# A change to a kernel

A Trainium2 kernel in Tile. Each change is traced through the code before it is run; then its result is given, and at the end why.

## The inputs

From the reference program:

~~~python
D_MODEL = 2048
BATCH = 1
SEQ = 256
DEPTH = 2
GRID_W = 64
HEAD_DIM = 128
ROPE_THETA = 500000.0
ROPE_DIM = HEAD_DIM // 4
NORM_EPS = 1e-6
NA_HEADS = 8
NA_KH_MAX = 8
NA_KW = 16
SW_Q_HEADS = 8
SW_KV_HEADS = 2
SW_WINDOW = 128
SW_BLOCK = 128
DIFF_HEADS = 8
Q_BLOCK = 128
MEM_LEN = 256
MEM_HEADS = 4
D_FF = 4 * D_MODEL
NA_W = NA_HEADS * HEAD_DIM
SW_QW = SW_Q_HEADS * HEAD_DIM
SW_KVW = SW_KV_HEADS * HEAD_DIM
EVEN_IN = 3 * NA_W + SW_QW + 2 * SW_KVW
EVEN_OUT = NA_W + SW_QW
DIFF_W = DIFF_HEADS * 2 * HEAD_DIM
ODD_IN = 3 * DIFF_W
MEM_W = MEM_HEADS * HEAD_DIM
N_EVEN = (DEPTH + 1) // 2
N_ODD = DEPTH // 2
kernel_name = "hybrid_natten_swa_diffattn_encoder"
_drawn_inputs = setup_inputs
def setup_inputs(seed: int = 0) -> dict:
    key = jax.random.key(seed)
    ks = jax.random.split(key, 32)
    f32 = jnp.float32
    def w(k, shape, fan_in):
        return jax.random.normal(k, shape, f32) * fan_in ** -0.5
    def gain(k, shape):
        return 1.0 + 0.05 * jax.random.normal(k, shape, f32)
    return {
        "x": jax.random.normal(ks[0], (BATCH, SEQ, D_MODEL), f32),
        "mem": jax.random.normal(ks[1], (BATCH, MEM_LEN, D_MODEL), f32),
        "even_w_in": w(ks[2], (N_EVEN, D_MODEL, EVEN_IN), D_MODEL),
        "even_w_out": w(ks[3], (N_EVEN, EVEN_OUT, D_MODEL), EVEN_OUT),
        "na_rpb": 0.5 * jax.random.normal(ks[4], (N_EVEN, NA_HEADS, 2 * NA_KH_MAX - 1, 2 * NA_KW - 1), f32),
        "sw_sinks": jax.random.normal(ks[5], (N_EVEN, SW_Q_HEADS), f32),
        "odd_w_in": w(ks[6], (N_ODD, D_MODEL, ODD_IN), D_MODEL),
        "odd_w_out": w(ks[7], (N_ODD, DIFF_W, D_MODEL), DIFF_W),
        "diff_lam_q1": 0.1 * jax.random.normal(ks[8], (N_ODD, HEAD_DIM), f32),
        "diff_lam_k1": 0.1 * jax.random.normal(ks[9], (N_ODD, HEAD_DIM), f32),
        "diff_lam_q2": 0.1 * jax.random.normal(ks[10], (N_ODD, HEAD_DIM), f32),
        "diff_lam_k2": 0.1 * jax.random.normal(ks[11], (N_ODD, HEAD_DIM), f32),
        "diff_subln_g": gain(ks[12], (N_ODD, 2 * HEAD_DIM)),
        "mix_pre_g": gain(ks[13], (DEPTH, D_MODEL)),
        "mix_post_g": gain(ks[14], (DEPTH, D_MODEL)),
        "mem_norm_g": gain(ks[15], (DEPTH, D_MODEL)),
        "mem_pre_g": gain(ks[16], (DEPTH, D_MODEL)),
        "mem_post_g": gain(ks[17], (DEPTH, D_MODEL)),
        "mem_wq": w(ks[18], (DEPTH, D_MODEL, MEM_W), D_MODEL),
        "mem_wk": w(ks[19], (DEPTH, D_MODEL, MEM_W), D_MODEL),
        "mem_wv": w(ks[20], (DEPTH, D_MODEL, MEM_W), D_MODEL),
        "mem_wo": w(ks[21], (DEPTH, MEM_W, D_MODEL), MEM_W),
        "mlp_pre_g": gain(ks[22], (DEPTH, D_MODEL)),
        "mlp_post_g": gain(ks[23], (DEPTH, D_MODEL)),
        "mlp_w_up": w(ks[24], (DEPTH, D_MODEL, D_FF), D_MODEL),
        "mlp_w_down": w(ks[25], (DEPTH, D_FF, D_MODEL), D_FF),
    }
def setup_inputs(seed=0):
    import zlib
    import numpy as np
    out = dict(_drawn_inputs(seed))
    spreads = {}
    factors = {'sw_sinks': 8.0,
     'diff_lam_q1': 4.38,
     'diff_lam_k1': 5.743,
     'diff_lam_q2': 4.481,
     'diff_lam_k2': 3.695,
     'diff_subln_g': 2.699}
    for name, (base, spread) in spreads.items():
        noise = np.random.default_rng([zlib.crc32(name.encode()), seed]).standard_normal(out[name].shape)
        drawn = base * np.exp(spread * noise) if base else spread * noise
        out[name] = __import__('jax').numpy.asarray(drawn.astype(out[name].dtype))
    for name, factor in factors.items():
        out[name] = (out[name] * factor).astype(out[name].dtype)
    return out
~~~

## The kernel

This version passes the check below.

~~~python
import heapq
import math
from contextlib import ExitStack
import numpy as np
import concourse.bass as bass
import concourse.tile as tile
from concourse import mybir
from concourse._compat import with_exitstack
F32 = mybir.dt.float32
F32R = mybir.dt.float32r
BF16 = mybir.dt.bfloat16
AF = mybir.ActivationFunctionType
ALU = mybir.AluOpType
AX = mybir.AxisListType
P = 128
D = 2048
S = 256
KT = D // P
NT = S // P
NEPS = 1e-6
DH = 128
SCALE = DH ** -0.5
NEG = -1.0e30
GRID_W = 64
NA_KW = 16
NW = 9
NPB = 2
X_SHIFT = 24
NG = 16
D_TR, D_EV, D_ROPE = 8, 3, 8
SW_GAP, SW_T, SW_M = 4, 8, 7
NA_GAP, NA_T, NA_M = 5, 14, 9
ME_GAP, ME_T, ME_M = 5, 9, 12
D_TRS, D_RMS, D_EVM, D_EVU, M_TR, M_GO = 4, 13, 11, 6, 11, 1
A_ROPE, A_NA, M_AT = 10, 1, 8
A_DF, DF_GAP, DF_T, DF_M, DF_O = 6, 5, 7, 4, 8
AHEAD = 4
L_MQ, L_MV, L_UP, L_Q = 6, 5, 8, 6
START = (2, 6, "AAAaABaBabbraBBabababbbab")
G_MIX, G_MEM, G_MLP, G_MN = 0, 2, 4, 6
LAM_INIT = 0.8 - 0.6 * math.exp(-0.3 * 1)
C_COS, C_SIN, C_SWM, C_NAM, C_ID, C_N = 0, 64, 128, 512, 576, 704
def shape_constants():
    inv = np.float32(1.0) / (
        np.float32(500000.0) ** (np.arange(0, 32, 2, dtype=np.float32) / np.float32(32))
    )
    ang = np.arange(S, dtype=np.float32)[:, None] * inv[None, :].astype(np.float32)
    cos, sin = np.cos(ang), np.sin(ang)
    c = np.zeros((P, C_N), np.float32)
    for t in range(NT):
        r = slice(t * P, (t + 1) * P)
        c[:, C_COS + t * 32 : C_COS + t * 32 + 32] = np.concatenate([cos[r], cos[r]], 1)
        c[:, C_SIN + t * 32 : C_SIN + t * 32 + 32] = np.concatenate([-sin[r], sin[r]], 1)
        q = np.arange(t * P, (t + 1) * P)[:, None]
        k = np.arange(S)[None, :]
        c[:, C_SWM + P * (1 - t) : C_SWM + P * (1 - t) + S] = np.where(np.abs(q - k) <= 128, 0.0, NEG)
    j = (np.arange(P) % GRID_W)[:, None]
    st = np.clip(j - NA_KW // 2, 0, GRID_W - NA_KW)
    col = np.arange(GRID_W)[None, :]
    c[:, C_NAM : C_NAM + GRID_W] = np.where((col >= st) & (col < st + NA_KW), 0.0, NEG)
    c[:, C_ID : C_ID + P] = np.eye(P, dtype=np.float32)
    return c
@with_exitstack
def trunk(
    ctx: ExitStack, tc, consts, x, mem, even_w_in, even_w_out, na_rpb, sw_sinks, odd_w_in, odd_w_out,
    diff_lam_q1, diff_lam_k1, diff_lam_q2, diff_lam_k2, diff_subln_g, mix_pre_g, mix_post_g,
    mem_norm_g, mem_pre_g, mem_post_g, mem_wq, mem_wk, mem_wv, mem_wo, mlp_pre_g, mlp_post_g,
    mlp_w_up, mlp_w_down, out,
):
    nc = tc.nc
    V, A, G, PE = nc.vector, nc.scalar, nc.gpsimd, nc.tensor
    keep = ctx.enter_context(tc.tile_pool(name="keep", bufs=1))
    shift = ctx.enter_context(tc.tile_pool(name="shift", bufs=1))
    shift.tile([P, X_SHIFT], F32, name="shift")
    wp = ctx.enter_context(tc.tile_pool(name="wp", bufs=NW))
    rawp = ctx.enter_context(tc.tile_pool(name="rawp", bufs=3))
    gp = ctx.enter_context(tc.tile_pool(name="gp", bufs=1))
    sb = ctx.enter_context(tc.tile_pool(name="sb", bufs=1))
    sm = ctx.enter_context(tc.tile_pool(name="sm", bufs=3))
    dr = ctx.enter_context(tc.tile_pool(name="dr", bufs=1, space=bass.MemoryType.DRAM))
    ps = ctx.enter_context(tc.tile_pool(name="ps", bufs=1, space=bass.MemoryType.PSUM))
    h = keep.tile([P, NT, D], F32, name="h")
    y = keep.tile([P, NT, D], F32, name="y")
    xT = keep.tile([P, KT, 2, NT, P], F32R, name="xT")
    cst = keep.tile([P, C_N], F32, name="cst")
    mhalf = keep.tile([P, 1], F32, name="mhalf")
    sink = keep.tile([P, 8], F32, name="sink")
    gains = keep.tile([P, P], F32, name="gains")
    rsm = keep.tile([P, NT], F32, name="rsm")
    nlam = keep.tile([P, 1], F32, name="nlam")
    ident = cst[:, C_ID : C_ID + P]
    def mm_ps():
        return ps.tile([P, 512], F32, tag="mm", bufs=3, name="mm")
    def tr_ps():
        return ps.tile([P, 512], F32, tag="tr", bufs=2, name="tr")
    def at_ps():
        return ps.tile([P, 512], F32, tag="at", bufs=3, name="at")
    def bcast_row(row, n):
        return bass.AP(tensor=row.tensor, offset=row.offset, ap=[[0, P], [1, n]])
    def gain(row):
        g = gp.tile([P, D], F32, tag="g", name="g")
        nc.sync.dma_start(g, bcast_row(row, D))
        return g
    pe = ctx.enter_context(tc.manual_schedule(engines={mybir.EngineType.PE}))
    class Line:
        def __init__(self):
            self.now, self.q, self.n = 0, [], 0
        def later(self, ticks, fn):
            self.n += 1
            heapq.heappush(self.q, (self.now + ticks, self.n, fn))
        def when(self, ticks, ready, fn):
            def go():
                if ready():
                    fn()
                else:
                    self.later(1, go)
            self.later(ticks, go)
        def tick(self):
            self.now += 1
            while self.q and self.q[0][0] <= self.now:
                heapq.heappop(self.q)[2]()
        def until(self, done):
            while not done():
                self.now, _, fn = heapq.heappop(self.q)
                fn()
    line = Line()
    class Weights:
        def __init__(self):
            self.specs, self.tiles, self.n, self.wait, self.open = [], {}, 0, [], set()
            self.goal, self.live = -1, 0
        def plan_in(self, src, n0, g, spare=(), gate=None):
            a = len(self.specs)
            for kp in range(8):
                tag = spare[kp] if kp < len(spare) else None
                self.specs.append((src, 2 * kp, n0, tag, gate if tag is not None else None, g))
            return a
        def plan_out(self, src, k0):
            a = len(self.specs)
            for n in range(4):
                for kp in range(2):
                    self.specs.append((src, k0 + 2 * kp, n * 512, None, None, None))
            return a
        def load(self, j):
            src, k0, n0, tag, _, g = self.specs[j]
            raw = rawp.tile([P, 2, 512], F32, tag="raw", name="raw")
            nc.sync.dma_start(
                raw, src[k0 * P : (k0 + 2) * P, n0 : n0 + 512].rearrange("(k p) n -> p k n", p=P)
            )
            if tag is None:
                w = wp.tile([P, 2, 2, 512], F32R, tag="w", name="w")
            else:
                w = sb.tile([P, 2, 2, 512], F32R, tag=tag, bufs=1, name="w")
            if g is None:
                A.copy(w[:, 0], raw)
                V.tensor_tensor(w[:, 1], raw, w[:, 0].bitcast(F32), ALU.subtract)
            else:
                for kk in range(2):
                    gk = gains[:, g * KT + k0 + kk : g * KT + k0 + kk + 1]
                    A.activation(w[:, 0, kk], raw[:, kk], AF.Copy, scale=gk)
                    V.scalar_tensor_tensor(
                        w[:, 1, kk], raw[:, kk], gk, w[:, 0, kk].bitcast(F32), ALU.mult, ALU.subtract
                    )
            self.tiles[j] = w
        def pump(self):
            while self.n < min(self.goal + 1, len(self.specs)):
                _, _, _, tag, g, _ = self.specs[self.n]
                if g is None or g in self.open:
                    if tag is None:
                        if self.live == NW:
                            return
                        self.live += 1
                    self.load(self.n)
                else:
                    self.wait.append(self.n)
                self.n += 1
        def upto(self, j):
            self.goal = max(self.goal, j)
            self.pump()
        def free(self, gate):
            self.open.add(gate)
            for j in self.wait:
                self.load(j)
            self.wait = []
        def get(self, j):
            self.upto(j + AHEAD)
            return self.tiles[j]
        def done(self, j):
            if self.specs[j][3] is not None:
                return
            self.live -= 1
            self.pump()
    W = Weights()
    class Issued:
        def __init__(self):
            self.at, self.keep, self.x, self.h = set(), [], {}, [0, 0]
        def wrote(self, tile_, t):
            self.at.add((id(tile_), t))
            self.keep.append(tile_)
        def has(self, *tiles):
            return all((id(a), t) in self.at for a in tiles for t in range(NT))
        def has_x(self, t, n, of_mem):
            return self.x[t, n] == ("mem" if of_mem else self.h[t])
    I = Issued()
    PAIRS = ((0, 0), (0, 1), (1, 0))
    def mm3(pt, lhs, rhs, first, last):
        for i, (a, b) in enumerate(PAIRS):
            PE.matmul(pt, lhs(a), rhs(b), start=first and i == 0, stop=last and i == 2)
    def xT_lhs(kt, t):
        return lambda a: xT[:, kt, a, t, :]
    def in_step(pt, u, kp, t):
        w = W.get(u + kp)
        line.until(lambda: I.has_x(t, kp // 2, W.specs[u + kp][5] >= G_MN))
        for kk in range(2):
            kt = 2 * kp + kk
            mm3(pt, xT_lhs(kt, t), lambda b: w[:, b, kk, :], kt == 0, kt == KT - 1)
            if kk == 1 and t == NT - 1:
                W.done(u + kp)
            line.tick()
    def in_block(u, evac, lag=0, between=None):
        pts = {}
        for i in range(8 + lag):
            for t, kp in enumerate((i, i - lag)):
                if not 0 <= kp < 8:
                    continue
                if kp == 0:
                    pts[t] = mm_ps()
                in_step(pts[t], u, kp, t)
                if kp == 7 and lag:
                    evac(t, pts[t])
                    if between is not None:
                        between(t)
        if not lag:
            for t in range(NT):
                evac(t, pts[t])
    def out_block(u, lt, first, done=None, stagger=False):
        def chunk(t, n):
            pt = mm_ps()
            for kt in range(4):
                w = W.get(u + 2 * n + kt // 2)
                mm3(
                    pt, lambda a: lt[:, a, kt, t * P : (t + 1) * P], lambda b: w[:, b, kt % 2, :],
                    kt == 0, kt == 3,
                )
                if kt % 2 == 1 and t == NT - 1:
                    W.done(u + 2 * n + kt // 2)
                line.tick()
            ysl = y[:, t, n * 512 : (n + 1) * 512]
            if done is not None:
                if first:
                    done(t, n, pt)
                else:
                    V.tensor_tensor(ysl, pt, ysl, ALU.add)
                    done(t, n, ysl)
            elif first:
                A.copy(ysl, pt)
            else:
                V.tensor_tensor(ysl, pt, ysl, ALU.add)
        order = [(t, n) for t in range(NT) for n in range(4)]
        for t, n in order if stagger else sorted(order, key=lambda x: x[1]):
            chunk(t, n)
    def sumsq(dst, src):
        j = sb.tile([P, 512], BF16, tag="junk", bufs=1, name="junk")
        A.activation(j[:, : src.shape[-1]], src, AF.Square, accum_out=dst)
    def inv_sqrt(b):
        r = sm.tile([P, 1], F32, tag="rr", name="rr", bufs=10)
        G.tensor_tensor(r, b, mhalf, ALU.pow)
        return r
    def rstd(ss, n, width):
        b = sm.tile([P, 1], F32, tag="rb", name="rb")
        if n > 1:
            V.tensor_reduce(b, ss[:, 0:n], AX.X, ALU.add)
        else:
            b = ss
        V.tensor_scalar(b, b, 1.0 / width, NEPS, ALU.mult, ALU.add)
        return inv_sqrt(b)
    def split_x(t, n, src):
        a, b = (xT[:, 4 * n : 4 * n + 4, i, t, :] for i in range(2))
        A.copy(a, src)
        V.tensor_tensor(b, src, a.bitcast(F32), ALU.subtract)
    def transposed(t, n):
        pt = tr_ps()
        for i in range(4):
            k = 4 * n + i
            PE.transpose(pt[:, i * P : (i + 1) * P], h[:, t, k * P : (k + 1) * P], ident)
        split_x(t, n, pt.rearrange("p (k c) -> p k c", c=P))
        I.x[t, n] = I.h[t]
    def rms_of_h(t):
        ss = sm.tile([P, 4], F32, tag="ss", name="ss")
        for n in range(4):
            sumsq(ss[:, n : n + 1], h[:, t, n * 512 : (n + 1) * 512])
        return rstd(ss, 4, D)
    class Leave:
        def __init__(self, post, pre, eps=None):
            self.post, self.pre, self.eps = post, pre, eps
            self.ss = [sm.tile([P, 4], F32, tag="ssl", name="ssl") for _ in range(NT)]
            self.part = [sm.tile([P, 1], F32, tag="part", name="part") for _ in range(NT)]
            self.next = [None] * NT
        def __call__(self, t, n, c):
            ss, part = self.ss[t], self.part[t]
            sumsq(ss[:, n : n + 1], c)
            ys = [y[:, t, m * 512 : (m + 1) * 512] for m in range(4)]
            if n == 3 and c.space != bass.MemoryType.PSUM:
                ys[3] = sb.tile([P, 512], F32, tag="p", bufs=NPB, name="y3")
            V.tensor_tensor(ys[n], c, self.post[:, n * 512 : (n + 1) * 512], ALU.mult)
            if n == 2:
                V.tensor_reduce(part, ss[:, 0:3], AX.X, ALU.add)
                e = NEPS if self.eps is None else self.eps[t]
                V.tensor_scalar(part, part, 1.0 / D, e, ALU.mult, ALU.add)
            if n < 3:
                return
            b = sm.tile([P, 1], F32, tag="rb", name="rb")
            V.tensor_scalar(b, ss[:, 3:4], 1.0 / D, part, ALU.mult, ALU.add)
            r = inv_sqrt(b)
            I.h[t] += 1
            for m in range(4):
                sl = slice(m * 512, (m + 1) * 512)
                V.scalar_tensor_tensor(h[:, t, sl], ys[m], r, h[:, t, sl], ALU.mult, ALU.add)
                if self.pre is None:
                    nc.sync.dma_start(out[0, t * P : (t + 1) * P, sl], h[:, t, sl])
                else:
                    line.later(D_TR + D_TRS * m, lambda m=m: transposed(t, m))
            if self.pre is not None:
                line.later(D_TR + D_RMS, lambda: self.next.__setitem__(t, rms_of_h(t)))
    def split_to(hi, lo, src):
        A.copy(hi, src)
        V.tensor_tensor(lo, src, hi.bitcast(F32), ALU.subtract)
    def scaled_split(dst, t, w, src, r):
        A.activation(dst[:, 0, t, :w], src, AF.Copy, scale=r)
        V.scalar_tensor_tensor(
            dst[:, 1, t, :w], src, r, dst[:, 0, t, :w].bitcast(F32), ALU.mult, ALU.subtract
        )
    def rope(tile_, t, nh):
        v = tile_.rearrange("p (h d) -> p h d", d=DH)
        cos = cst[:, C_COS + t * 32 : C_COS + t * 32 + 32].unsqueeze(1).broadcast_to([P, nh, 32])
        sin = cst[:, C_SIN + t * 32 : C_SIN + t * 32 + 32].unsqueeze(1).broadcast_to([P, nh, 32])
        u = sb.tile([P, 4, 32], F32, tag="rope", bufs=1, name="rope")
        V.tensor_tensor(u[:, :nh, 0:16], v[:, :nh, 16:32], sin[:, :, 0:16], ALU.mult)
        V.tensor_tensor(u[:, :nh, 16:32], v[:, :nh, 0:16], sin[:, :, 16:32], ALU.mult)
        V.tensor_tensor(v[:, :nh, 0:32], v[:, :nh, 0:32], cos, ALU.mult)
        V.tensor_tensor(v[:, :nh, 0:32], v[:, :nh, 0:32], u[:, :nh], ALU.add)
    def evac_T(dst, r, q=False, roped=0, width=512, ev=None):
        def f(t, pt):
            rt = r[t]
            assert rt is not None
            if q:
                rt = sm.tile([P, 1], F32, tag="rs", name="rs", bufs=4)
                V.tensor_scalar_mul(rt, r[t], SCALE)
            u = sb.tile([P, 512], F32, tag="q", bufs=2, name="q")
            A.activation(u[:, :width], pt[:, :width], AF.Copy, scale=rt)
            if roped:
                rope(u[:, :width], t, roped)
            def turn():
                tp = tr_ps()
                n = width // P
                for i in range(n):
                    PE.transpose(tp[:, i * P : (i + 1) * P], u[:, i * P : (i + 1) * P], ident)
                d = [dst[:, a, t, 0:n, :].rearrange("p k c -> p (k c)") for a in range(2)]
                split_to(d[0], d[1], tp[:, :width])
                I.wrote(dst, t)
            line.later(D_ROPE + t if roped else (D_EV if ev is None else ev) + t, turn)
        return f
    def evac_V(dst, r):
        def f(t, pt):
            assert r[t] is not None
            scaled_split(dst, t, 512, pt, r[t])
            I.wrote(dst, t)
        return f
    def qT_tile():
        return sb.tile([P, 2, NT, 4, P], F32R, tag="qT", bufs=1, name="qT")
    def kT_tile():
        return sb.tile([P, 2, NT, 4, P], F32R, tag="kT", bufs=1, name="kT")
    def v_tile():
        return sb.tile([P, 2, NT, 512], F32R, tag="v", bufs=1, name="v")
    def lt_tile(tag="lt"):
        return sb.tile([P, 2, 4, S], F32R, tag=tag, bufs=1, name="lt")
    def scores(qT, qh, kT, kh):
        sc = at_ps()
        for t in range(NT):
            mm3(sc[:, t * S : (t + 1) * S], lambda a: qT[:, a, t, qh, :], lambda b: kT[:, b, :, kh, :], True, True)
        return sc
    def softmax(sc, bias=None, snk=None):
        p = sb.tile([P, NT, S], F32, tag="p", bufs=NPB, name="p")
        m = sm.tile([P, NT], F32, tag="m", name="m")
        scv = sc.rearrange("p (t k) -> p t k", t=NT)
        if bias is not None:
            for t in range(NT):
                init = snk if snk is not None else 3.0 * NEG
                V.tensor_tensor_reduce(
                    p[:, t], scv[:, t], bias(t), 1.0, init, ALU.add, ALU.max, m[:, t : t + 1]
                )
        else:
            V.tensor_reduce(m, scv, AX.X, ALU.max)
        nm = sm.tile([P, NT], F32, tag="nm", name="nm")
        V.tensor_scalar_mul(nm, m, -1.0)
        s = sm.tile([P, NT], F32, tag="s", name="s")
        for t in range(NT):
            A.activation(
                p[:, t], (p if bias is not None else scv)[:, t], AF.Exp, bias=nm[:, t : t + 1],
                accum_out=s[:, t : t + 1],
            )
        if snk is not None:
            e = sm.tile([P, NT], F32, tag="e", name="e")
            A.activation(e, nm, AF.Exp, bias=snk)
            V.tensor_tensor(s, s, e, ALU.add)
        r = sm.tile([P, NT], F32, tag="r", name="r")
        V.reciprocal(r, s)
        return p, r
    def p_T(p, tag="pT"):
        pT = sb.tile([P, 2, NT, S], F32R, tag=tag, bufs=2 if tag == "pT" else 1, name="pT")
        tp = at_ps()
        for t in range(NT):
            for kt in range(NT):
                PE.transpose(tp[:, kt * S + t * P : kt * S + (t + 1) * P], p[:, t, kt * P : (kt + 1) * P], ident)
        d = [pT[:, a].rearrange("p k q -> p (k q)") for a in range(2)]
        split_to(d[0], d[1], tp)
        return pT
    class Heads:
        def __init__(self, qT, kT, kh, v, vh, bias=None, snk=None, tags=("pT",) * 4, lag=(5, 7, 3)):
            self.lag = lag
            self.a = (qT, kT, kh, v, vh, bias, snk, tags)
            self.lt, self.n, self.pT = None, 0, [None] * 4
        def probs(self, i):
            qT, kT, kh, v, vh, bias, snk, tags = self.a
            b = bias(i) if bias is not None else None
            sc = scores(qT, i, kT, kh(i))
            p, r = softmax(sc, b, snk(i) if snk is not None else None)
            for t in range(NT):
                V.tensor_scalar_mul(p[:, t], p[:, t], r[:, t : t + 1])
            def turn():
                self.pT[i] = p_T(p, tags[i])
            line.later(self.lag[1], turn)
        def mix(self, i):
            v, vh = self.a[3], self.a[4]
            if self.lt is None:
                self.lt = lt_tile()
            o = at_ps()
            for kt in range(NT):
                mm3(
                    o[:, :S], lambda a: v[:, a, kt, vh(i) * DH : (vh(i) + 1) * DH],
                    lambda b: self.pT[i][:, b, kt, :], kt == 0, kt == NT - 1,
                )
            split_to(self.lt[:, 0, i, :], self.lt[:, 1, i, :], o[:, :S])
            self.n += 1
        def start(self, at, mix=True):
            qT, kT, v = self.a[0], self.a[1], self.a[3]
            for i in range(4):
                line.when(at + self.lag[0] * i, lambda: I.has(qT, kT), lambda i=i: self.probs(i))
                if mix:
                    line.when(
                        at + sum(self.lag[1:]) + self.lag[0] * i,
                        lambda i=i: self.pT[i] is not None and I.has(v), lambda i=i: self.mix(i),
                    )
            return self
        def finish(self):
            line.until(lambda: self.n == 4)
            return self.lt
    V.memset(mhalf, -0.5)
    w_in, w_out, o_in, o_out = even_w_in[0], even_w_out[0], odd_w_in[0], odd_w_out[0]
    U = {"kv": W.plan_in(w_in, 4096, G_MIX)}
    nc.sync.dma_start(ident, consts[:, C_ID : C_ID + P])
    graw = sb.tile([P, P], F32, tag="q", bufs=2, name="graw")
    for i, a in enumerate((mix_pre_g, mem_pre_g, mlp_pre_g, mem_norm_g)):
        nc.sync.dma_start(graw[32 * i : 32 * i + 32, :], a.rearrange("l (k p) -> (l k) p", p=P))
    def load_x(t, eng, ns):
        for n in ns:
            sl = slice(n * 512, (n + 1) * 512)
            eng.dma_start(h[:, t, sl], x[0, t * P : (t + 1) * P, sl])
    load_x(0, nc.scalar, (0, 1))
    gp_ = at_ps()
    PE.transpose(gp_[:, :P], graw, ident)
    V.tensor_copy(gains, gp_[:, :P])
    U["qs0"] = W.plan_in(w_in, 3072, G_MIX)
    U["qs1"] = W.plan_in(w_in, 3584, G_MIX)
    U["os0"] = W.plan_out(w_out, 8)
    U["qa0"] = W.plan_in(w_in, 0, G_MIX)
    U["os1"] = W.plan_out(w_out, 12)
    U["ka0"] = W.plan_in(w_in, 1024, G_MIX)
    U["va0"] = W.plan_in(w_in, 2048, G_MIX)
    U["qa1"] = W.plan_in(w_in, 512, G_MIX)
    U["oa0"] = W.plan_out(w_out, 0)
    U["ka1"] = W.plan_in(w_in, 1536, G_MIX)
    U["va1"] = W.plan_in(w_in, 2560, G_MIX)
    def plan_rest(l, o):
        U["mk", l] = W.plan_in(mem_wk[l], 0, G_MN + l)
        U[o] = W.plan_out(w_out if l == 0 else o_out, 4 if l == 0 else 12)
        U["mq", l] = W.plan_in(mem_wq[l], 0, G_MEM + l, ("v",), ("mq", l))
        U["mv", l] = W.plan_in(mem_wv[l], 0, G_MN + l)
        U["mo", l] = W.plan_out(mem_wo[l], 0)
        U["up", l, 0] = W.plan_in(mlp_w_up[l], 0, G_MLP + l, ("qT", "kT", "v"), ("up", l))
        for g in range(NG):
            if g + 1 < NG:
                U["up", l, g + 1] = W.plan_in(mlp_w_up[l], 512 * (g + 1), G_MLP + l)
            U["dn", l, g] = W.plan_out(mlp_w_down[l], 4 * g)
    plan_rest(0, "oa1")
    U["q", 0] = W.plan_in(o_in, 0, G_MIX + 1, ("lt", "kT", "v"), "odd")
    for b in range(4):
        if b == 0:
            U["k", 0] = W.plan_in(o_in, 2048, G_MIX + 1)
        U["v", b] = W.plan_in(o_in, 4096 + 512 * b, G_MIX + 1)
        if b < 3:
            U["q", b + 1] = W.plan_in(o_in, 512 * (b + 1), G_MIX + 1)
            U["k", b + 1] = W.plan_in(o_in, 2048 + 512 * (b + 1), G_MIX + 1)
            U["o", b] = W.plan_out(o_out, 4 * b)
    plan_rest(1, "o3")
    memT = dr.tile([P, NT, KT, P], F32, name="memT")
    RSM = [rsm[:, t : t + 1] for t in range(NT)]
    mss = [sm.tile([P, 4], F32, tag="ss", name="ss") for _ in range(NT)]
    def mem_transposed(t, n):
        c = sb.tile([P, 512], F32, tag="q", bufs=2, name="mc")
        nc.sync.dma_start(c, mem[0, t * P : (t + 1) * P, n * 512 : (n + 1) * 512])
        def turn():
            sumsq(mss[t][:, n : n + 1], c)
            tp = tr_ps()
            for i in range(4):
                PE.transpose(tp[:, i * P : (i + 1) * P], c[:, i * P : (i + 1) * P], ident)
            d = sb.tile([P, 4, P], F32, tag="mt", bufs=2, name="mt")
            A.copy(d.rearrange("p k c -> p (k c)"), tp)
            nc.sync.dma_start(memT[:, t, 4 * n : 4 * n + 4, :], d)
            if n == 3:
                V.tensor_copy(RSM[t], rstd(mss[t], 4, D))
                I.wrote(memT, t)
        line.later(6, turn)
    def mem_x(t, n):
        d = sb.tile([P, 4, P], F32, tag="mt", bufs=2, name="mt")
        nc.sync.dma_start(d, memT[:, t, 4 * n : 4 * n + 4, :])
        split_x(t, n, d)
        I.x[t, n] = "mem"
    def mem_k(l):
        kT = kT_tile()
        line.until(lambda: I.has(memT))
        for n in range(4):
            for t in range(NT):
                mem_x(t, n)
        in_block(U["mk", l], evac_T(kT, RSM, ev=D_EVM))
        return kT
    def mem_and_mlp(l, R, kT, nxt):
        qT = qT_tile()
        def between(t):
            for n in range(4):
                mem_x(t, n)
        in_block(U["mq", l], evac_T(qT, R, q=True, ev=D_EVM), lag=L_MQ, between=between)
        v = v_tile()
        hd = Heads(qT, kT, lambda i: i, v, lambda i: i, tags=("pT", "pT", "qT", "kT"), lag=(ME_GAP, ME_T, ME_M)).start(M_AT, mix=False)
        in_block(U["mv", l], evac_V(v, RSM), lag=L_MV)
        for i in range(4):
            line.until(lambda: hd.pT[i] is not None)
            hd.mix(i)
        lv = Leave(gain(mem_post_g[l : l + 1]), G_MLP + l)
        hd.finish()
        W.free(("up", l))
        out_block(U["mo", l], hd.lt, True, lv, stagger=True)
        R = lv.next
        def split_u(ut, j, pts):
            s = sb.tile([P, 512], F32, tag="p", bufs=NPB, name="s")
            for i, pt in enumerate(pts):
                e = sb.tile([P, S], F32, tag="ue", bufs=2, name="ue")
                A.copy(e, pt[:, S:])
                V.tensor_tensor(s[:, i * S : (i + 1) * S], pt[:, :S], e, ALU.add)
            A.activation(s, s, AF.Relu)
            A.activation(s, s, AF.Square)
            d = [ut[:, a, j : j + 2, :].rearrange("p k c -> p (k c)") for a in range(2)]
            split_to(d[0], d[1], s)
        def up(g):
            ut = lt_tile(("lt", "qT")[g % 2])
            if g == 0:
                left = [0, 1]
                def ev(t, pt):
                    q = sb.tile([P, 512], F32, tag="q", bufs=2, name="u")
                    A.activation(q, pt, AF.Relu)
                    def turn():
                        tp = tr_ps()
                        for i in range(4):
                            PE.transpose(tp[:, i * P : (i + 1) * P], q[:, i * P : (i + 1) * P], ident)
                        s = sb.tile([P, 512], F32, tag="p", bufs=NPB, name="s")
                        A.activation(s, tp, AF.Square)
                        sv = s.rearrange("p (k c) -> p k c", c=P)
                        split_to(ut[:, 0, :, t * P : (t + 1) * P], ut[:, 1, :, t * P : (t + 1) * P], sv)
                    line.later(D_EVU, turn)
                in_block(U["up", l, 0], ev, lag=L_UP)
                return ut
            pts = [at_ps() for _ in range(3)] + [mm_ps()]
            for kp in range(8):
                w = W.get(U["up", l, g] + kp)
                for t in range(NT):
                    line.until(lambda: I.has_x(t, kp // 2, False))
                for part in (0, 1) if kp % 2 == 0 else (1, 0):
                    for nt in range(4):
                        for kk in range(2):
                            wn = w[:, part, kk, nt * P : (nt + 1) * P]
                            both = xT[:, 2 * kp + kk].rearrange("p a t c -> p (a t c)")
                            if part == 0:
                                PE.matmul(
                                    pts[nt], wn, both, start=kp + kk == 0, stop=kp == 7 and kk == 1
                                )
                            else:
                                PE.matmul(pts[nt][:, :S], wn, both[:, :S], start=False, stop=False)
                        if nt % 2 == 1:
                            line.tick()
                W.done(U["up", l, g] + kp)
            for b in range(2):
                split_u(ut, 2 * b, pts[2 * b : 2 * b + 2])
            return ut
        uts = {0: up(0)}
        lv = None
        for g in range(NG):
            if g + 1 < NG:
                uts[g + 1] = up(g + 1)
            last = g == NG - 1
            if last and l == 0:
                W.free("odd")
            if last:
                eps = []
                for r in R:
                    q = sm.tile([P, 1], F32, tag="r2", name="r2")
                    V.tensor_tensor(q, r, r, ALU.mult)
                    V.reciprocal(q, q)
                    V.tensor_scalar(q, q, q, NEPS, ALU.mult, ALU.mult)
                    eps.append(q)
                lv = Leave(gain(mlp_post_g[l : l + 1]), nxt, eps)
            out_block(U["dn", l, g], uts.pop(g), g == 0, lv, stagger=last)
        return lv.next
    R = [None] * NT
    scr = dr.tile([8, GRID_W, 465], F32, name="scr")
    rp = na_rpb.rearrange("o h a x -> (o h) (a x)")
    def na_bias(hh):
        bt = sb.tile([P, 6, GRID_W], F32, tag="bias", bufs=2, name="bias")
        o = scr[0:1, 0:1, 0:1]
        for i in range(2):
            off = o.offset + hh * GRID_W * 465 + (5 - i) * 31 + 15
            nc.sync.dma_start(
                bt[i * GRID_W : (i + 1) * GRID_W],
                bass.AP(tensor=o.tensor, offset=off, ap=[[464, GRID_W], [31, 6], [1, GRID_W]]),
            )
        m = cst[:, C_NAM : C_NAM + GRID_W].unsqueeze(1).broadcast_to([P, 6, GRID_W])
        V.tensor_tensor(bt, bt, m, ALU.add)
        bv = bt.rearrange("p u c -> p (u c)")
        return lambda t: bv[:, (2 - 2 * t) * GRID_W : (2 - 2 * t) * GRID_W + S]
    def sw_bias(i):
        return lambda t: cst[:, C_SWM + P * (1 - t) : C_SWM + P * (1 - t) + S]
    kTs, vs = kT_tile(), v_tile()
    turn_k = evac_T(kTs, R, roped=2, width=256)
    def ev_kv(t, pt):
        turn_k(t, pt)
        scaled_split(vs, t, 256, pt[:, 256:512], R[t])
        I.wrote(vs, t)
    pts = [mm_ps() for _ in range(NT)]
    W.upto(0)
    load_x(0, nc.sync, (2, 3))
    W.upto(START[0])
    load_x(1, nc.sync, (0, 1, 2, 3))
    W.upto(START[1])
    nc.sync.dma_start(cst[:, :C_ID], consts[:, :C_ID])
    nc.sync.dma_start(sink, bcast_row(sw_sinks, 8))
    W.upto(7)
    steps, done_ = [0, 0], [0, 0]
    for c in START[2]:
        t = int(c.lower() == "b")
        if c in "AB":
            transposed(t, steps[t])
            steps[t] += 1
        elif c == "r":
            for t in range(NT):
                R[t] = rms_of_h(t)
        else:
            in_step(pts[t], U["kv"], done_[t], t)
            done_[t] += 1
    for t in range(NT):
        ev_kv(t, pts[t])
    qT = qT_tile()
    in_block(U["qs0"], evac_T(qT, R, q=True, roped=4))
    nc.sync.dma_start(scr, bass.AP(tensor=rp.tensor, offset=rp.offset, ap=[[465, 8], [0, GRID_W], [1, 465]]))
    def sw(b, qT):
        return Heads(
            qT, kTs, lambda i: b, vs, lambda i: b, sw_bias, lambda i: sink[:, 4 * b + i : 4 * b + i + 1],
            lag=(SW_GAP, SW_T, SW_M),
        ).start(A_ROPE)
    def na(b, qT, kT, v):
        return Heads(qT, kT, lambda i: i, v, lambda i: i, lambda i: na_bias(4 * b + i), lag=(NA_GAP, NA_T, NA_M)).start(A_NA)
    hd = sw(0, qT)
    qT = qT_tile()
    in_block(U["qs1"], evac_T(qT, R, q=True, roped=4))
    out_block(U["os0"], hd.finish(), True)
    hd = sw(1, qT)
    qT = qT_tile()
    in_block(U["qa0"], evac_T(qT, R, q=True))
    out_block(U["os1"], hd.finish(), False)
    for t in range(NT):
        for n in range(4):
            line.later(M_TR * (4 * t + n) + M_GO, lambda t=t, n=n: mem_transposed(t, n))
    kT, v = kT_tile(), v_tile()
    in_block(U["ka0"], evac_T(kT, R))
    in_block(U["va0"], evac_V(v, R))
    hd = na(0, qT, kT, v)
    qT = qT_tile()
    in_block(U["qa1"], evac_T(qT, R, q=True))
    out_block(U["oa0"], hd.finish(), False)
    kT, v = kT_tile(), v_tile()
    in_block(U["ka1"], evac_T(kT, R))
    in_block(U["va1"], evac_V(v, R))
    hd = na(1, qT, kT, v)
    kT = mem_k(0)
    lv = Leave(gain(mix_post_g[0:1]), G_MEM)
    hd.finish()
    W.free(("mq", 0))
    out_block(U["oa1"], hd.lt, False, lv, stagger=True)
    R = mem_and_mlp(0, lv.next, kT, G_MIX + 1)
    lamv = keep.tile([P, 4], F32, name="lamv")
    for i, a in enumerate((diff_lam_q1, diff_lam_q2, diff_lam_k1, diff_lam_k2)):
        nc.sync.dma_start(lamv[:, i : i + 1], a.rearrange("o d -> d o"))
    ones = sb.tile([P, P], F32, tag="mt", bufs=2, name="ones")
    V.memset(ones, 1.0)
    lprod = sm.tile([P, 2], F32, tag="lprod", name="lprod")
    V.tensor_tensor(lprod, lamv[:, 0:2], lamv[:, 2:4], ALU.mult)
    subg = keep.tile([P, 256], F32, name="subg")
    nc.sync.dma_start(subg, bcast_row(diff_subln_g, 256))
    V.tensor_scalar_mul(subg, subg, 1.0 - LAM_INIT)
    def lam():
        lp = at_ps()
        PE.matmul(lp[:, 0:2], ones, lprod, start=True, stop=True)
        le = sm.tile([P, 2], F32, tag="le", name="le")
        A.activation(le, lp[:, 0:2], AF.Exp)
        V.tensor_scalar(nlam, le[:, 0:1], -1.0, -LAM_INIT, ALU.mult, ALU.add)
        V.tensor_tensor(nlam, nlam, le[:, 1:2], ALU.add)
    class DiffHeads:
        def __init__(self, qT, kT, v):
            self.a, self.lt, self.n = (qT, kT, v), None, 0
        def start(self, at):
            for i in range(2):
                self.head(i, at + DF_GAP * i)
            return self
        def finish(self):
            line.until(lambda: self.n == 2)
            return self.lt
        def head(self, i, at):
            qT, kT, v = self.a
            pr, st = [], {}
            def probs(mp):
                pr.append(softmax(scores(qT, 2 * i + mp, kT, 2 * i + mp)))
                if mp == 0:
                    return
                (p0, r0), (p1, r1) = pr
                c2 = sm.tile([P, NT], F32, tag="c2", name="c2")
                V.tensor_scalar_mul(c2, r1, nlam)
                for t in range(NT):
                    V.tensor_scalar_mul(p1[:, t], p1[:, t], c2[:, t : t + 1])
                    V.scalar_tensor_tensor(p0[:, t], p0[:, t], r0[:, t : t + 1], p1[:, t], ALU.mult, ALU.add)
            def turn():
                st["pT"] = p_T(pr[0][0])
            def mix():
                pT = st["pT"]
                o = at_ps()
                for t in range(NT):
                    for kt in range(NT):
                        mm3(
                            o[:, t * S : (t + 1) * S], lambda a: pT[:, a, kt, t * P : (t + 1) * P],
                            lambda b: v[:, b, kt, i * 256 : (i + 1) * 256], kt == 0, kt == NT - 1,
                        )
                on = st["on"] = sb.tile([P, NT, 256], F32, tag="mt", bufs=2, name="on")
                for t in range(NT):
                    ot = o[:, t * S : (t + 1) * S]
                    ss = sm.tile([P, 1], F32, tag="sso", name="sso")
                    sumsq(ss, ot)
                    V.scalar_tensor_tensor(on[:, t], ot, rstd(ss, 1, 256), subg, ALU.mult, ALU.mult)
            def turn_o():
                if self.lt is None:
                    self.lt = lt_tile()
                tp = tr_ps()
                for t in range(NT):
                    for e in range(2):
                        PE.transpose(
                            tp[:, e * S + t * P : e * S + (t + 1) * P], st["on"][:, t, e * P : (e + 1) * P], ident
                        )
                d = [self.lt[:, a, 2 * i : 2 * i + 2, :].rearrange("p k c -> p (k c)") for a in range(2)]
                split_to(d[0], d[1], tp)
                self.n += 1
            line.when(at, lambda: I.has(qT, kT), lambda: probs(0))
            line.when(at + 1, lambda: len(pr) == 1, lambda: probs(1))
            line.when(at + DF_T, lambda: len(pr) == 2, turn)
            line.when(at + DF_T + DF_M, lambda: "pT" in st and I.has(v), mix)
            line.when(at + DF_T + DF_M + DF_O, lambda: "on" in st, turn_o)
    qT, kT, v = qT_tile(), kT_tile(), v_tile()
    in_block(U["q", 0], evac_T(qT, R, q=True, roped=4), lag=L_Q)
    lam()
    in_block(U["k", 0], evac_T(kT, R, roped=4))
    for b in range(4):
        in_block(U["v", b], evac_V(v, R))
        hd = DiffHeads(qT, kT, v).start(A_DF)
        if b < 3:
            qT = qT_tile()
            in_block(U["q", b + 1], evac_T(qT, R, q=True, roped=4))
            kT = kT_tile()
            in_block(U["k", b + 1], evac_T(kT, R, roped=4))
            out_block(U["o", b], hd.finish(), b == 0)
            v = v_tile()
        else:
            kT = mem_k(1)
            lv = Leave(gain(mix_post_g[1:2]), G_MEM + 1)
            hd.finish()
            W.free(("mq", 1))
            out_block(U["o3"], hd.lt, False, lv, stagger=True)
    mem_and_mlp(1, lv.next, kT, None)
_INS = [
    "x", "mem", "even_w_in", "even_w_out", "na_rpb", "sw_sinks", "odd_w_in", "odd_w_out",
    "diff_lam_q1", "diff_lam_k1", "diff_lam_q2", "diff_lam_k2", "diff_subln_g", "mix_pre_g", "mix_post_g",
    "mem_norm_g", "mem_pre_g", "mem_post_g", "mem_wq", "mem_wk", "mem_wv", "mem_wo", "mlp_pre_g",
    "mlp_post_g", "mlp_w_up", "mlp_w_down",
]
def kernel(**inputs):
    import concourse.bacc as _bacc
    import concourse.tile as _tile
    from concourse.bass_utils import run_bass_kernel_spmd as _run
    nc = _bacc.Bacc("TRN2", target_bir_lowering=False, num_devices=1, dynamic_dma_scratch_size=1024)
    arrays = {"consts": shape_constants()}
    for name in _INS:
        arrays[name] = np.ascontiguousarray(inputs[name])
    aps = {
        k: nc.dram_tensor(f"in_{k}", a.shape, mybir.dt.from_np(a.dtype), kind="ExternalInput").ap()
        for k, a in arrays.items()
    }
    out = nc.dram_tensor("out", (1, S, D), F32, kind="ExternalOutput").ap()
    with _tile.TileContext(nc) as tc:
        trunk(tc, out=out, **aps)
    r = _run(nc, [{f"in_{k}": a for k, a in arrays.items()}], core_ids=[0])
    return r.results[0]["out"]
~~~

## The check

Each version is built for the chip and then run in the instruction-level simulator with its race detector on. The run must end, and the outputs must be finite and agree with the reference within bounds. A version can fail by a data race, a semaphore race, a deadlock, NaN or inf, wrong values, a read of memory that it has not written, or a refusal by the build. The simulator fills memory that was never written with NaN and refuses most reads of bytes that still belong to an earlier tile. Tile gives a tile its slot at its first write; tiles of one tag take their slots in the order in which the code first writes them, while other ready work may be reordered; a deadlock over slots is found when the kernel is built. The race detector takes semaphore waits and drains, with what follows from them, as order. Queue order serves between TensorE's matmuls and transposes, except in the row-tile case below; on another engine it does not order a compute instruction's write after an earlier compute instruction's read, whatever the distance. It also counts as data races, when nothing orders them, two engines on one PSUM bank and 32-partition quadrant, reads included; two matmuls from different row tiles of one tiling mode into one bank and quadrant; and two Pool instructions in which different Q7 cores both read or both write the same 16 partitions, the cores being counted from each operand's start partition. A wait on an engine's compute instruction covers its earlier compute instructions. Most reads of SBUF or PSUM bytes last written under another tensor's name are refused, padding included.

## Change 1, to the kernel above

~~~diff
--- before.py
+++ after.py
@@ -457,6 +457,7 @@
     V.memset(mhalf, -0.5)
     w_in, w_out, o_in, o_out = even_w_in[0], even_w_out[0], odd_w_in[0], odd_w_out[0]
     U = {"kv": W.plan_in(w_in, 4096, G_MIX)}
+    W.upto(0)
     nc.sync.dma_start(ident, consts[:, C_ID : C_ID + P])
     graw = sb.tile([P, P], F32, tag="q", bufs=2, name="graw")
     for i, a in enumerate((mix_pre_g, mem_pre_g, mlp_pre_g, mem_norm_g)):
~~~

### Trace

1. There is one hunk. It inserts `W.upto(0)` directly after `U = {"kv": W.plan_in(w_in, 4096, G_MIX)}`, ahead of the `ident` DMA, the `graw` DMAs, `load_x(0, nc.scalar, (0, 1))`, the transpose into `gp_` and `V.tensor_copy(gains, gp_[:, :P])`. It touches `W.goal`, `W.n`, `W.live`, one slot of tag `raw` (3 bufs), one slot of tag `w` (9 bufs), the sync queue, ScalarE, VectorE and the tile `gains`. No PSUM bank and no hand-written semaphore is named.

2. Run the call. `plan_in` with `spare=()` and `gate=None` appends eight specs `(src, 2*kp, 4096, None, None, 0)`, because `G_MIX` is 0. `upto(0)` sets `goal = max(-1, 0) = 0` and calls `pump`. The loop test is `0 < min(1, 8)`, which holds. In `pump`, `g` is the gate field, None, so the first branch is taken; `tag` is None and `live` is 0, not `NW` = 9. `live` becomes 1, `load(0)` runs, and `n` becomes 1. The loop then stops. So exactly one load is issued here, j = 0.

3. Does the later original `W.upto(0)` repeat the load? There `goal` stays 0, `n` is 1, and `1 < 1` fails, so it does nothing. `W.upto(START[0])` with 2 loads j = 1 and 2, and `W.upto(6)` and `W.upto(7)` reach j = 7. Each spec is loaded once, `tiles[0]` is the one made here, and eight live tiles stay under 9. Slot counts close.

4. Operands of the moved `load(0)`. The DMA reads `src[0:256, 4096:4608]` into `raw` of shape [128, 2, 512]; the input is external, so those bytes exist. In `load` the field named `g` is the sixth of the spec, 0, not None. So the `else` branch runs, not `A.copy(w[:, 0], raw)`. For kk = 0 it takes `gk = gains[:, 0:1]`, and for kk = 1 `gains[:, 1:2]`.

5. Who writes `gains` before this? The quoted readers are `A.activation(w[:, 0, kk], raw[:, kk], AF.Copy, scale=gk)` and `V.scalar_tensor_tensor(w[:, 1, kk], raw[:, kk], gk, ...)`. The only writer in the kernel is `V.tensor_copy(gains, gp_[:, :P])`, now after the call in program order. Before the call, the only traced instruction on a tile is `V.memset(mhalf, -0.5)`, which writes another tile. Is `gains` initialised at allocation? `gains = keep.tile([P, P], F32, name="gains")` emits no write. The read therefore precedes every write of its bytes.

6. Can the scheduler move the read behind the later copy? Dependencies are recorded per instruction as it is traced: the two activations and the two VectorE instructions read first, and the copy comes after them as a write after a read. That edge pushes the copy behind the readers, the wrong way for rescue. `manual_schedule` names only the PE engine and says nothing of ScalarE or VectorE. Reordering of ready work cannot cross the edge. The bytes at columns 0 and 1 of `gains` are unwritten at the read on every schedule.

7. What do those bytes mean to the result? `scale` is a `[128, 1]` pointer operand, legal on ScalarE, and `gk` is a legal VectorE scalar; the ScalarE page of the Trainium skill says the scale multiplies each input before the function. An unset scale fills all of `w[:, 0, kk]`, then `w[:, 1, kk]`, for kt = 0 and 1 of the `kv` block, which feeds `kTs` and `vs`. NaN would travel onward if the read were let through. The read itself comes first, on a tile with no earlier write, so not even its slot has been given.

8. Other places. `ident` and `graw` move one DMA later on the sync queue, with no shared bytes. The `raw` slot order is unchanged, since j = 0 is still the first `raw` and the first `w`. Tag `q` and `at` keep their order. No new PSUM access appears.

9. Weighing: the read of `gains` ahead of its sole writer is certain on every schedule. The forecast is that the version fails by reading memory never written; NaN further on is the consequence should that read be allowed, and a refusal or stall over the unplaced tile is a less likely form of the same fault.

Verdict before the run: it reads memory that it has not written, or goes out of bounds (chance of passing: 2 in 100).

### Result

The version read memory that it had not written, or went out of bounds.

~~~text
RuntimeError: Attempt to read data for sbuf tensor gains_88 (id: 12) accessed memory that's uninitialized
~~~

## Trying a fix

Step 5 found this fault: `gains_88` in the message is the tile `gains`, read as `gk` before its only writer. The repair must keep the early weight DMA but leave the two scalings behind `V.tensor_copy(gains, gp_[:, :P])`, so fetch and scaling are separated.

~~~diff
--- before.py
+++ after.py
@@ -128,5 +128,5 @@
         def __init__(self):
             self.specs, self.tiles, self.n, self.wait, self.open = [], {}, 0, [], set()
-            self.goal, self.live = -1, 0
+            self.goal, self.live, self.raws = -1, 0, {}
         def plan_in(self, src, n0, g, spare=(), gate=None):
             a = len(self.specs)
@@ -141,10 +141,16 @@
                     self.specs.append((src, k0 + 2 * kp, n * 512, None, None, None))
             return a
-        def load(self, j):
-            src, k0, n0, tag, _, g = self.specs[j]
+        def fetch(self, j):
+            src, k0, n0 = self.specs[j][:3]
             raw = rawp.tile([P, 2, 512], F32, tag="raw", name="raw")
             nc.sync.dma_start(
                 raw, src[k0 * P : (k0 + 2) * P, n0 : n0 + 512].rearrange("(k p) n -> p k n", p=P)
             )
+            self.raws[j] = raw
+        def load(self, j):
+            _, k0, _, tag, _, g = self.specs[j]
+            if j not in self.raws:
+                self.fetch(j)
+            raw = self.raws.pop(j)
             if tag is None:
                 w = wp.tile([P, 2, 2, 512], F32R, tag="w", name="w")
@@ -458,5 +464,5 @@
     w_in, w_out, o_in, o_out = even_w_in[0], even_w_out[0], odd_w_in[0], odd_w_out[0]
     U = {"kv": W.plan_in(w_in, 4096, G_MIX)}
-    W.upto(0)
+    W.fetch(0)
     nc.sync.dma_start(ident, consts[:, C_ID : C_ID + P])
     graw = sb.tile([P, P], F32, tag="q", bufs=2, name="graw")
~~~

`W.fetch(0)` writes only a `raw` tile from an external input. The original later `W.upto(0)` still finds `n` at 0 and consumes that tile after `gains` is written. Spec 0 is fetched once, `live` counts as before, and the first of 3 `raw` slots is merely held longer, with no other `raw` asked for in between. The DMA order on the sync queue changes, but its data dependencies are tracked, so little risk remains. Chance of passing: 95 in 100.

The patched version passed the check.

The pass confirms that the weight DMA can be issued early while both scalings stay behind the write of `gains`; the patched version was not run on a chip. The patch cures the fault and adds no extra order. It gives up the early scaling of spec 0, which cannot precede `gains`, and holds one `raw` slot from the early fetch to the original `W.upto(0)`. The code shows no other place to mend.

## Why change 1 failed

The deciding rule, that a tile must be written before it is read, is the checker's, shown by the message. Before the change, program order protected these lines: the first `W.upto(0)` stood after `V.tensor_copy(gains, gp_[:, :P])`, and Tile made the readers wait for that copy. A chip would be harmed too: by the code, the first two weight slices of the `kv` block would be scaled by whatever those bytes held, and `self.tiles[0]` is never rebuilt.

The trace in hindsight. Steps 4 and 5 decided it: spec 0 takes the gain branch, and `gains` has no earlier writer. Step 6 rightly closed the hope that scheduling would put the copy first.

The result settles step 9's doubt: the run reported the uninitialized read, not NaN in an output or a stall over the unplaced tile. The patched version passed with the same early DMA, so only the scaling had to stay late.

To carry over. When a prefetch call is moved earlier, follow it through every instruction it issues, not only its DMA, and check that what each instruction reads, here a per-partition scale in `gains`, is written ahead of that instruction, either before the call or earlier within it, as `raw` is.
